# Two-block transformer: modulated FFNs, differential, recurrent, dilated and memory attention

A Trainium2 kernel in Tile, and a series of changes to it. Each change is traced through the code, then its result is given.

The kernel keeps the activations in SBUF as eight feature-major chunks and takes them through two blocks of feed-forward, pooling, attention and recurrent stages. `wblk` loads fp32 weights through `nc.sync` and splits them into high and low parts on ScalarE and VectorE, and `mac3` adds three matmuls of those parts in PSUM. Working tiles come from pools by role: `page` takes the role it is given, or else `g` for wide tiles and `hp` for tiles of at most 272 columns. `stage` closes the old pools and opens new ones, with `hp=10` in the base stage `"2"` that serves the whole second block. Semaphores are generated from the recorded accesses, and a slot passes to the next tile of its tag once all accesses of the earlier tile are done.

## The inputs

The reference program's inputs, by name, type and shape:

~~~text
x: float32 [1, 256, 1024]
c: float32 [1, 1024]
ctx: float32 [1, 256, 1024]
c_ctx: float32 [1024]
ada_w: float32 [2, 1024, 9216]
ada_b: float32 [2, 9216]
norm_g: float32 [2, 3, 1024]
ffn_w_in: float32 [2, 2, 1024, 5632]
ffn_w_out: float32 [2, 2, 2816, 1024]
pool_w: float32 [1, 4, 256, 256]
pool_scale: float32 [1, 1024]
diff_w_qkv: float32 [1, 1024, 3072]
diff_lam: float32 [1, 4, 64]
diff_subln_g: float32 [1, 128]
diff_w_o: float32 [1, 1024, 1024]
nat_w_qkv: float32 [0, 1024, 3072]
nat_b_qkv: float32 [0, 3072]
nat_rpb: float32 [0, 16, 15, 31]
nat_w_o: float32 [0, 1024, 1024]
nat_b_o: float32 [0, 1024]
final_g: float32 [1024]
mem_2: float32 [1, 256, 1024]
ffn_pre_norm_2: float32 [2, 1024]
ffn_pre_w_in_2: float32 [2, 1024, 5632]
ffn_pre_w_out_2: float32 [2, 2816, 1024]
mix_norm_2: float32 [2, 1024]
ffn_post_norm_2: float32 [2, 1024]
ffn_post_w_in_2: float32 [2, 1024, 5632]
ffn_post_w_out_2: float32 [2, 2816, 1024]
mem_norm_2: float32 [2, 1024]
mem_w_kv_2: float32 [2, 1024, 512]
mem_q_norm_2: float32 [2, 64]
mem_k_norm_2: float32 [2, 64]
a_w_in_2: float32 [1, 1024, 2816]
a_shift_mu_2: float32 [1, 2560]
a_w0_2: float32 [1, 768]
a_w_up_2: float32 [1, 64, 768]
a_a0_2: float32 [1, 768]
a_a_up_2: float32 [1, 64, 768]
a_g_up_2: float32 [1, 128, 768]
a_kk_scale_2: float32 [1, 768]
a_k_a_2: float32 [1, 768]
a_r_k_2: float32 [1, 12, 64]
a_lnx_g_2: float32 [1, 768]
a_lnx_b_2: float32 [1, 768]
a_w_out_2: float32 [1, 1024, 1024]
b_w_q_2: float32 [1, 1024, 1024]
b_q_norm_2: float32 [1, 64]
b_w_out_2: float32 [1, 512, 1024]
kv_norm_2: float32 [1024]
kv_w_2: float32 [1024, 1536]
kv_k_norm_2: float32 [64]
rel_bias_2: float32 [32, 12]
~~~

## The kernel

This version passes the check below. Parts that the changes do not touch are left out, as marked.

~~~python
import math
from contextlib import ExitStack
import concourse.bass as bass
import concourse.tile as tile
from concourse import mybir
from concourse._compat import with_exitstack
F32 = mybir.dt.float32
F32R = mybir.dt.float32r
I32 = mybir.dt.int32
AF = mybir.ActivationFunctionType
ALU = mybir.AluOpType
AX = mybir.AxisListType
PSUM = bass.MemoryType.PSUM
DRAM = bass.MemoryType.DRAM
D = 1024
NC = 8
T = 256
FF = 2816
HALF = 11
EPS = 1e-6
LNX_EPS = 64e-5
LAM_INIT = 0.8 - 0.6 * math.exp(-0.3)
CONSTS = [("ident", 128), ("blk", 128), ("blk2", 2), ("perm", 128), ("cos", 256), ("sin", 256), ("smask", 256), ("gmask", 128),
          ("lmask", 448), ("eye2", 128), ("hsel", 256)]
NCONST = sum(w for _, w in CONSTS)
MAGIC = 0x5F3759DF
class Core:
    def __init__(self, ctx, tc, a):
# ... lines 29 to 36 left out
        self.ones = self.cst.tile([128, 128], F32, name="ones")
        nc.vector.memset(self.ones, 1.0)
        self.magic = self.cst.tile([128, 1], I32, name="magic")
        nc.vector.memset(self.magic, MAGIC)
    def pool(self, name, bufs, ctx=None, **k):
        return (ctx or self.ctx).enter_context(self.tc.tile_pool(name=name, bufs=bufs, **k))
    def stage(self, name, banks, base=False, **bufs):
        for n in (1, 0) if base else (1,):
            if self.scopes[n] is not None:
                self.scopes[n].close()
                self.scopes[n] = None
        sc = self.scopes[0 if base else 1] = ExitStack()
        self.pages.update({r: self.pool(r + name, b, sc) for r, b in bufs.items()})
        self.banks.update({r: self.pool("m" + r + name, b, sc, space=PSUM) for r, b in banks.items()})
    def close(self):
        for n in (1, 0):
            self.scopes[n].close()
    def load_consts(self):
        nc = self.nc
        t = self.cst.tile([128, NCONST], F32, name="consts")
        nc.sync.dma_start(out=t, in_=self.a["consts"])
        o = 0
        for n, w in CONSTS:
            setattr(self, n, t[:, o:o + w])
            o += w
        self.vecs = self.cst.tile([128, NV], F32, name="vecs")
        nc.sync.dma_start(out=self.vecs, in_=self.a["vecs"])
    def page(self, dt=F32, name="pg", n=512, role=None):
        role = role or ("g" if n > 272 else "hp")
        return self.pages[role].tile([128, n], dt, tag=role, name=name)
    def bank(self, name, role="s"):
        return self.banks[role].tile([128, 512], F32, tag=role, name=name)
    def mm(self, name):
        return self.bank(name, "m")
    def ms(self, name):
        return self.bank(name, "s")
    def sm(self, shape, name="sm", tag=None):
        return self.smp.tile(shape, F32, tag=tag or name, name=name)
    def wblk(self, src, n):
        nc = self.nc
        raw = self.rawp.tile([128, 2048], F32, tag="raw", name="raw")
        nc.sync.dma_start(out=raw[:, :n], in_=src)
        hi = self.whp.tile([128, 2048], F32R, tag="hi", name="whi")
        lo = self.wlp.tile([128, 2048], F32R, tag="lo", name="wlo")
        h = n // 2
        for s in (slice(0, h), slice(h, n)):
            nc.scalar.copy(out=hi[:, s], in_=raw[:, s])
            nc.vector.tensor_sub(lo[:, s], raw[:, s], hi[:, s].bitcast(F32))
        return hi, lo
    def mac3(self, out, wh, wl, xh, xl, start, stop):
        mmul = self.nc.tensor.matmul
        mmul(out, lhsT=wh, rhs=xh, start=start, stop=False)
        mmul(out, lhsT=wh, rhs=xl, start=False, stop=False)
        mmul(out, lhsT=wl, rhs=xh, start=False, stop=stop)
    def split(self, hi, lo, x):
        self.nc.scalar.copy(out=hi, in_=x)
        self.nc.vector.tensor_sub(lo, x, hi.bitcast(F32))
    def scaled_split(self, hi, lo, x, col):
        self.nc.scalar.mul(out=hi, in_=x, mul=col)
        self.nc.vector.scalar_tensor_tensor(out=lo, in0=x, scalar=col, in1=hi.bitcast(F32), op0=ALU.mult, op1=ALU.subtract)
    def rsqrt(self, out, v, n):
        nc = self.nc
        y = self.sm([128, n], "rs_y")
        u = self.sm([128, n], "rs_u")
        vi, yi = v.bitcast(I32), y.bitcast(I32)
        nc.vector.tensor_scalar(out=yi, in0=vi, scalar1=1, scalar2=None, op0=ALU.logical_shift_right)
        nc.vector.tensor_sub(yi, self.magic.to_broadcast([128, n]), yi)
        for i in range(3):
            o = out if i == 2 else y
            nc.vector.scalar_tensor_tensor(out=u, in0=y, scalar=-0.5, in1=y, op0=ALU.mult, op1=ALU.mult)
            nc.vector.tensor_tensor(out=u, in0=u, in1=v, op=ALU.mult)
            nc.vector.scalar_tensor_tensor(out=o, in0=u, scalar=1.5, in1=y, op0=ALU.add, op1=ALU.mult)
    def stats(self, x, bc=True):
        nc = self.nc
        acc = self.page(name="acc", n=256)
        for k in range(NC):
            if k == 0:
                nc.scalar.square(out=acc, in_=x[k])
            else:
                q = self.page(name="sq", n=256)
                nc.scalar.square(out=q, in_=x[k])
# ... lines 118 to 123 left out
        r = self.sm([128, 2], "st_r")
        self.rsqrt(r, v, 2)
        if not bc:
            return r, None
# ... lines 128 to 135 left out
    def modulate(self, s, i, rb, A, B, xh, xl):
        nc = self.nc
        for k in range(NC):
            sl = slice(i * T, i * T + T)
            h = self.page(name="h", n=256)
            nc.vector.tensor_tensor(out=h, in0=s[k][i], in1=rb, op=ALU.mult)
            nc.vector.tensor_scalar(out=h, in0=h, scalar1=A(k), scalar2=B(k), op0=ALU.mult, op1=ALU.add)
            nc.scalar.copy(out=xh[k][:, sl], in_=h)
            nc.vector.tensor_sub(xl[k][:, sl], h, xh[k][:, sl].bitcast(F32))
    def swiglu_in(self, w, j, k0, xh, xl, gh, gl, sl):
# ... lines 146 to 157 left out
        nc.vector.tensor_sub(gl[:, sl], sg[:, :n], gh[:, sl].bitcast(F32))
    def ffn_first(self, s, x, w_in, w_out, gm, streams, post, lead=2, tail=2, fill=()):
        nc = self.nc
        norm, xh, xl = x
        full = slice(0, T * len(streams))
        parts = [slice(c, c + T) for c in streams]
        for half in range(2):
            g = {}
            def w1(j):
                g[j] = self.page(F32R, "gh"), self.page(F32R, "gl")
                return self.wblk(w_in[half * HALF + j], 2048)
            j0 = 0
            if half == 0 and len(parts) > 1:
                ws = []
                for i, sl in enumerate(parts):
                    norm(i)
                    for j in range(lead):
                        if i == 0:
                            ws.append(w1(j))
                        self.swiglu_in(ws[j], j, 0, xh, xl, *g[j], sl)
                j0 = lead
# ... lines 179 to 184 left out
            if half == 0:
                gate = self.gate_cols(*gm, f"gate{gm[0]}{gm[1]}")
            def p2(d, w, sl):
                n = sl.stop - sl.start
# ... lines 189 to 192 left out
                for i, q in enumerate(parts):
                    if q.start >= sl.start and q.stop <= sl.stop:
                        o = slice(q.start - sl.start, q.stop - sl.start)
                        nc.vector.scalar_tensor_tensor(out=s[d][i], in0=ps[:, o], scalar=gate(d, i), in1=s[d][i], op0=ALU.mult, op1=ALU.add)
            cut = NC - tail if half == 1 and len(parts) > 1 else NC
            for d in range(cut):
                if fill:
# ... lines 200 to 209 left out
    def ada_setup(self):
        nc = self.nc
        cc = self.sm([128, NC, 2], "cc")
        nc.sync.dma_start(out=cc, in_=self.a["cc"])
        self.sc = self.cst.tile([128, NC, 32], F32, name="sc")
        nc.vector.memset(self.sc, 0.0)
        nc.scalar.activation(out=self.sc[:, :, 0:2], in_=cc, func=AF.Silu)
        self.mod = [self.cst.tile([128, 72, 2], F32, name=f"mod{l}") for l in range(2)]
    def ada_steps(self, l, r):
        nc, a = self.nc, self.a
        ng = 4 if r < 4 else 2
        box = {}
        def step(k):
            if k == 0:
                box["ps"] = self.mm("adp")
            raw = self.rawp.tile([128, 2048], F32, tag="raw", name="raw")
# ... lines 226 to 242 left out
    def vec(self, name, i=0, n=1):
        o = VEC[name] + i
        return self.vecs[:, o:o + n]
    def mcol(self, l, m):
        t = self.mod[l]
        return lambda k, i: t[:, m * 8 + k, i:i + 1]
    def scale_cols(self, l, n, m, name):
        t = self.cst.tile([128, NC, 2], F32, name=name)
        g = self.vec("norm_g", (l * 3 + n) * 8, 8).rearrange("p (k o) -> p k o", o=1)
        self.nc.vector.scalar_tensor_tensor(out=t, in0=self.mod[l][:, m * 8:m * 8 + 8, :], scalar=1.0,
                                            in1=g.to_broadcast([128, NC, 2]), op0=ALU.add, op1=ALU.mult)
        return lambda k, i: t[:, k, i:i + 1]
    def gate_cols(self, l, m, name):
        t = self.cst.tile([128, NC, 2], F32, name=name)
        self.nc.vector.tensor_scalar(out=t, in0=self.mod[l][:, m * 8:m * 8 + 8, :], scalar1=0.5, scalar2=None, op0=ALU.mult)
        return lambda k, i: t[:, k, i:i + 1]
    def pool_stream(self, s, i, rb, A, B, coef):
        nc = self.nc
        par = {}
        for k in range(NC):
# ... lines 263 to 270 left out
            while half < w:
                o = self.page(name="pw", n=272)
                lo, hi = 8 - w // 2, 264 + w // 2 - 2 * half
                if 2 * half == w:
                    nc.vector.tensor_add(o[:, 8:264], cur[:, 8 - half:264 - half], cur[:, 8:264])
                else:
                    nc.vector.tensor_add(o[:, lo:hi], cur[:, lo:hi], cur[:, lo + half:hi + half])
                cur, half = o, 2 * half
# ... lines 279 to 291 left out
    def diff_attention(self, s, xh, xl, norm1, wqkv, wo, gate):
        nc = self.nc
        LI = LAM_INIT
# ... lines 295 to 302 left out
        nlam = self.cst.tile([128, 1], F32, name="nlam")
        nc.vector.tensor_sub(nlam, le[:, 1:2], le[:, 0:1])
        nc.vector.tensor_scalar(out=nlam, in0=nlam, scalar1=-LI, scalar2=None, op0=ALU.add)
        subg = self.cst.tile([128, 1], F32, name="subg")
        nc.vector.tensor_scalar(out=subg, in0=self.vec("diff_subln_g"), scalar1=1.0 - LI, scalar2=None, op0=ALU.mult)
        def rope(out, ps):
            x = self.page(name="rx", n=256, role="qt")
            nc.scalar.copy(out=x, in_=ps)
            pr = self.mm("prot")
            nc.tensor.matmul(pr[:, :T], lhsT=self.perm, rhs=x, start=True, stop=True)
            t = self.page(name="rt", n=256, role="qt")
            nc.vector.tensor_tensor(out=t, in0=pr[:, :T], in1=self.sin, op=ALU.mult)
            nc.vector.tensor_tensor(out=x, in0=x, in1=self.cos, op=ALU.mult)
            nc.vector.tensor_add(out, x, t)
        def fm(ps, w, e, sl):
            for k in range(NC):
                c = slice(k * 256 + e * 128, k * 256 + e * 128 + 128)
                self.mac3(ps, w[0][:, c], w[1][:, c], xh[k][:, sl], xl[k][:, sl], k == 0, k == NC - 1)
        def tm(ps, w, t):
            for k in range(NC):
                c = slice(k * 256, k * 256 + 256)
                sl = slice(t * 128, t * 128 + 128)
                self.mac3(ps, xh[k][:, sl], xl[k][:, sl], w[0][:, c], w[1][:, c], k == 0, k == NC - 1)
        oh = [self.page(F32R, "oh", role="oh") for _ in range(NC)]
        for b in range(4):
            q, kt, v = {}, {}, {}
            wk = self.wblk(wqkv[4 + b], 2048)
            wq = self.wblk(wqkv[b], 2048)
            wv = self.wblk(wqkv[8 + b], 2048)
            for e in range(2):
# ... lines 333 to 337 left out
                ps = self.mm("pq")
                fm(ps[:, :T], wq, e, slice(0, T))
                rope(q[e], ps[:, :T])
            for t in range(2):
# ... lines 342 to 358 left out
            for e in range(2):
                for t in range(2):
                    n = e * 2 + t
                    mx = self.sm([128, 2], "amx")
                    ex = []
                    for j in range(2):
                        ps = self.bank("psc", "a")
# ... lines 366 to 369 left out
                        nc.vector.tensor_scalar(out=nm, in0=mx[:, j:j + 1], scalar1=-0.125, scalar2=None, op0=ALU.mult)
                        x = self.page(name="ex", role="at")
                        nc.scalar.activation(out=x, in_=ps, func=AF.Exp, bias=nm, scale=0.125, accum_out=l[:, n, j:j + 1])
                        ex.append(x)
                    c = self.sm([128, 1], "ac")
                    nc.vector.reciprocal(c, l[:, n, 1:2])
                    nc.vector.scalar_tensor_tensor(out=c, in0=l[:, n, 0:1], scalar=c, in1=nlam, op0=ALU.mult, op1=ALU.mult)
                    nc.vector.scalar_tensor_tensor(out=ex[0], in0=ex[1], scalar=c, in1=ex[0], op0=ALU.mult, op1=ALU.add)
                    pt = self.bank("pat", "a")
                    for m in range(4):
                        nc.tensor.transpose(pt[:, m * 128:m * 128 + 128], ex[0][:, m * 128:m * 128 + 128], self.ident)
                    at = self.page(name="at", role="at")
                    nc.scalar.copy(out=at, in_=pt)
                    for m in range(4):
                        nc.tensor.matmul(po[:, n * 128:n * 128 + 128], lhsT=at[:, m * 128:m * 128 + 128],
                                         rhs=v[m // 2][:, (m % 2) * 256 + e * 128:(m % 2) * 256 + e * 128 + 128], start=m == 0, stop=m == 3)
            ss = self.sm([128, 4], "ass")
            junk = self.page(name="asq", role="at")
            for n in range(4):
                nc.scalar.activation(out=junk[:, n * 128:n * 128 + 128], in_=po[:, n * 128:n * 128 + 128], func=AF.Square, accum_out=ss[:, n:n + 1])
            r0 = self.sm([128, 4], "ar0")
            nc.vector.reciprocal(r0, l[:, :, 0])
            f = self.sm([128, 4], "af")
            nc.vector.tensor_tensor(out=f, in0=r0, in1=r0, op=ALU.mult)
            nc.vector.tensor_tensor(out=f, in0=f, in1=ss, op=ALU.mult)
            nc.vector.tensor_scalar(out=f, in0=f, scalar1=1.0 / 128, scalar2=EPS, op0=ALU.mult, op1=ALU.add)
            self.rsqrt(f, f, 4)
            nc.vector.tensor_tensor(out=f, in0=f, in1=r0, op=ALU.mult)
            on = self.page(name="on", role="at")
            for n in range(4):
                nc.vector.tensor_scalar(out=on[:, n * 128:n * 128 + 128], in0=po[:, n * 128:n * 128 + 128], scalar1=f[:, n:n + 1], scalar2=None, op0=ALU.mult)
            pt = self.bank("pot", "a")
            for n in range(4):
                nc.tensor.transpose(pt[:, n * 128:n * 128 + 128], on[:, n * 128:n * 128 + 128], self.ident)
            for e in range(2):
                o = oh[2 * b + e]
                self.scaled_split(o[:, 0:T], o[:, T:2 * T], pt[:, e * 256:e * 256 + 256], subg)
        for b in range(4):
            w = self.wblk(wo[b], 2048)
# ... lines 409 to 415 left out
    def first_block(self, s):
        nc, a = self.nc, self.a
        def run(steps):
            for f in steps:
                f()
        w_in = lambda l, n: a["ffn_w_in"][l * 2 + n]
        w_out = lambda l, n: a["ffn_w_out"][l * 2 + n]
        st = {}
        ffn = lambda n: self.stage("ffn" + n, dict(f=4), g=24)
        ffn("1")
        run(self.ada_steps(0, 0))
# ... lines 427 to 430 left out
        def mod_norm(l, n, m, x, name):
            A = self.scale_cols(l, n, m + 1, name)
            B = self.mcol(l, m)
            return lambda i: self.modulate(s, i, st[i][1], lambda k: A(k, i), lambda k: B(k, i), *x)
        def parts():
            return [self.page(F32R, "xh", role="x") for _ in range(NC)], [self.page(F32R, "xl", role="x") for _ in range(NC)]
        def post(i):
            st[i] = self.stats([t[i] for t in s])
        for l in range(2):
            fill = rest if l == 0 else []
            x = parts()
            self.ffn_first(s, (mod_norm(l, 0, 0, x, f"A{l}0"), *x), w_in(l, 0), w_out(l, 0), (l, 2), (0, T), post, fill=fill)
            run(fill)
            if l == 0:
# ... lines 445 to 448 left out
                A = self.scale_cols(0, 1, 4, "A01")
                co = self.cst.tile([128, NC, 2], F32, name="pco")
                nc.vector.tensor_tensor(out=co, in0=self.mod[0][:, 40:48, :],
                                        in1=self.vec("pool_scale", 0, 8).rearrange("p (k o) -> p k o", o=1).to_broadcast([128, NC, 2]), op=ALU.mult)
                def mix(i):
                    self.pool_stream(s, i, st[i][1], A, self.mcol(0, 3), lambda k, i: co[:, k, i:i + 1])
                    post(i)
                x = parts()
                inner = mod_norm(0, 2, 6, x, "A02")
                def norm(i):
                    mix(i)
                    inner(i)
                self.ffn_first(s, (norm, *x), w_in(0, 1), w_out(0, 1), (0, 8), (0, T), post, fill=nxt)
                run(nxt)
            else:
                x = parts()
                norm = mod_norm(1, 1, 3, x, "A11")
                norm(0)
                self.stage("att", dict(a=4), oh=8, pr=8, at=6, qt=8)
                self.diff_attention(s, *x, lambda: norm(1), a["diff_w_qkv"], a["diff_w_o"], self.mcol(1, 5))
                post(0)
# ... lines 470 to 472 left out
        for k in range(NC):
            nc.vector.tensor_tensor(out=s[k][0], in0=s[k][0], in1=st[0][1], op=ALU.mult)
            nc.vector.tensor_scalar(out=s[k][0], in0=s[k][0], scalar1=self.vec("final_g", k), scalar2=None, op0=ALU.mult)
    def gained(self, s, gain):
        out = []
        for k in range(NC):
            p = self.page(F32R, "xg", role="x")
            self.scaled_split(p[:, 0:T], p[:, T:2 * T], s[k], gain(k))
            out.append((p[:, 0:T], p[:, T:2 * T]))
        return out
    def fm(self, ps, w, e, x, n=NC, wc=256):
        for k in range(n):
            c = slice(k * wc + e * 128, k * wc + e * 128 + 128)
            self.mac3(ps, w[0][:, c], w[1][:, c], *x[k], k == 0, k == n - 1)
    def tm(self, ps, w, t, x):
        for k in range(NC):
            c = slice(k * 256, k * 256 + 256)
            xt = [q[:, t * 128:t * 128 + 128] for q in x[k]]
            self.mac3(ps, *xt, w[0][:, c], w[1][:, c], k == 0, k == NC - 1)
    def ffn_second(self, s, gain, w_in, w_out, before=None):
        nc = self.nc
        x = self.gained(s, gain)
        rb = self.stats(s)[1]
        g = []
        for j in range(2 * HALF):
# ... lines 498 to 506 left out
            p = self.page(F32R, "g2")
            g.append((p[:, 0:T], p[:, T:2 * T]))
            self.split(*g[j], m)
        for d in range(NC):
# ... lines 511 to 517 left out
    def head_kv(self, x, r, w, nb, role):
        nc = self.nc
        ks, vs = [], []
        for b in range(2 * nb):
            wb = self.wblk(w[b], 2048)
            ps = self.mm("pkv")
            for t in range(2):
                self.tm(ps[:, t * T:t * T + T], wb, t, x)
            o = self.page(name="kvv", role=role if b >= nb else None)
            for t in range(2):
                nc.scalar.mul(out=o[:, t * T:t * T + T], in_=ps[:, t * T:t * T + T], mul=r[:, t:t + 1])
            if b >= nb:
                vs.append(o)
                continue
            sq = self.page(name="kvs")
            nc.scalar.square(out=sq, in_=o)
            ss = self.sm([128, 8], "kss")
            nc.vector.reduce_sum(ss, sq.rearrange("p (h d) -> p h d", d=64), axis=AX.X)
            nc.vector.tensor_scalar(out=ss, in0=ss, scalar1=1.0 / 64, scalar2=EPS, op0=ALU.mult, op1=ALU.add)
            self.rsqrt(ss, ss, 8)
            nc.vector.tensor_tensor(out=o.rearrange("p (h d) -> p h d", d=64), in0=o.rearrange("p (h d) -> p h d", d=64),
                                    in1=ss.rearrange("p (h o) -> p h o", o=1).to_broadcast([128, 8, 64]), op=ALU.mult)
            pt = self.ms("pkt")
            for e in range(2):
                for t in range(2):
                    nc.tensor.transpose(pt[:, e * T + t * 128:e * T + t * 128 + 128], o[:, t * T + e * 128:t * T + e * 128 + 128], self.ident)
            kt = self.page(name="kvt", role=role)
            nc.scalar.copy(out=kt, in_=pt)
            ks.append(kt)
        return ks, vs
    def query(self, ps, gain, ss, i, role):
        nc = self.nc
        q = self.page(name="qz", n=256, role=role)
        nc.scalar.mul(out=q, in_=ps, mul=gain)
        sq = self.page(name="qs", n=256)
        nc.scalar.square(out=sq, in_=ps)
        for t in range(2):
            nc.tensor.matmul(ss[:, t, 2 * i:2 * i + 2], lhsT=sq[:, t * 128:t * 128 + 128], rhs=self.blk2, start=True, stop=True)
        return q
    def query_scale(self, ss, r, n, name):
        nc = self.nc
        rr = self.sm([128, 2], "qrr")
        nc.vector.tensor_tensor(out=rr, in0=r, in1=r, op=ALU.mult)
        v = self.sm([128, 2, n], name + "v")
        for t in range(2):
            nc.vector.tensor_scalar(out=v[:, t, :], in0=ss[:, t, :], scalar1=rr[:, t:t + 1], scalar2=1.0 / 64, op0=ALU.mult, op1=ALU.mult)
        nc.vector.tensor_scalar(out=v, in0=v, scalar1=EPS, scalar2=None, op0=ALU.add)
        f = v.rearrange("p t n -> p (t n)")
        self.rsqrt(f, f, 2 * n)
        for t in range(2):
            nc.vector.tensor_scalar(out=v[:, t, :], in0=v[:, t, :], scalar1=r[:, t:t + 1], scalar2=0.125, op0=ALU.mult, op1=ALU.mult)
        return v
# ... lines 570 to 582 left out
    def mem_attention(self, q, sc, kv, out, role, bank):
        nc = self.nc
        kt, v = kv[0][0], kv[1][0]
        po = self.ms("mpo")
        l = self.sm([128, 8], "ml")
        for h in range(4):
            pr = slice(64 * (h % 2), 64 * (h % 2) + 64)
            ps = self.bank("mps", bank)
            for t in range(2):
                nc.tensor.matmul(ps[:, t * T:t * T + T], lhsT=q[h // 2][pr, t * 128:t * 128 + 128], rhs=kt[pr, (h // 2) * T:(h // 2) * T + T], start=True, stop=True)
            mx = self.sm([128, 2], "mmx")
            nc.vector.reduce_max(mx, ps.rearrange("p (t k) -> p t k", t=2), axis=AX.X)
            nc.vector.scalar_tensor_tensor(out=mx, in0=mx, scalar=-1.0, in1=sc[:, :, h], op0=ALU.mult, op1=ALU.mult)
            ex = self.page(name="mex", role=role)
            for t in range(2):
                nc.scalar.activation(out=ex[:, t * T:t * T + T], in_=ps[:, t * T:t * T + T], func=AF.Exp, bias=mx[:, t:t + 1], scale=sc[:, t, h:h + 1], accum_out=l[:, t * 4 + h:t * 4 + h + 1])
            pt = self.bank("mpt", bank)
            for m in range(2):
                for t in range(2):
                    nc.tensor.transpose(pt[:, m * T + t * 128:m * T + t * 128 + 128], ex[:, t * T + m * 128:t * T + m * 128 + 128], self.ident)
            et = self.page(name="met", role=role)
            nc.scalar.copy(out=et, in_=pt)
            for t in range(2):
                o = po[:, (t * 4 + h) * 64:(t * 4 + h) * 64 + 64]
                for m in range(2):
                    nc.tensor.matmul(o, lhsT=et[:, m * T + t * 128:m * T + t * 128 + 128], rhs=v[:, m * T + h * 64:m * T + h * 64 + 64], start=m == 0, stop=m == 1)
        self.attend_out(po, l, out, role)
    def project_out(self, s, w, y, n):
        nc = self.nc
        for b in range(4):
            wb = self.wblk(w[b], n * 256)
            for e in range(2):
                ps = self.mm("pwo")
                self.fm(ps[:, :T], wb, e, y, n)
                d = 2 * b + e
                nc.vector.tensor_tensor(out=s[d], in0=ps[:, :T], in1=s[d], op=ALU.add)
    def rwkv_mix(self, s, kv, y):
        nc, a = self.nc, self.a
        x = self.gained(s, lambda k: self.vec("mix_norm", k))
        r, rb = self.stats(s)
        lora = [self.page(name="lora", role="lora") for _ in range(3)]
        for i in range(3):
            nc.sync.dma_start(out=lora[i], in_=a["lora"][:, i * 512:i * 512 + 512])
        up = lambda c: lora[c // 4][:, (c % 4) * 128:(c % 4) * 128 + 128]
        wa0 = self.sm([128, 12], "wa0")
        nc.vector.tensor_scalar(out=wa0, in0=self.vec("a_w0", 0, 12), scalar1=0.5, scalar2=None, op0=ALU.mult)
        mu1 = self.sm([128, 20], "mu1")
        nc.vector.tensor_scalar(out=mu1, in0=self.vec("a_shift_mu", 0, 20), scalar1=-1.0, scalar2=1.0, op0=ALU.mult, op1=ALU.add)
        w_in = a["a_w_in"]
        def project(c, wb):
            ps = self.mm("prw")
            self.fm(ps[:, :T], wb, c % 2, x)
            return ps
        def shifted(c, wb):
            ps = project(c, wb)
            p = self.page(name="sh", n=260, role="pj")
            nc.vector.tensor_tensor(out=p[:, 4:260], in0=ps[:, :T], in1=rb, op=ALU.mult)
            nc.gpsimd.memset(p[:, 3:4], 0.0)
            o = self.page(name="pj", n=256, role="pj")
            nc.scalar.mul(out=o, in_=p[:, 4:260], mul=mu1[:, c:c + 1])
            nc.vector.scalar_tensor_tensor(out=o, in0=p[:, 3:259], scalar=self.vec("a_shift_mu", c), in1=o, op0=ALU.mult, op1=ALU.add)
            return o
        wb = self.wblk(w_in[9], 2048)
        wa, gl = shifted(18, wb), shifted(19, wb)
        nc.scalar.activation(out=wa[0:64, :], in_=wa[0:64, :], func=AF.Tanh)
        nc.scalar.activation(out=gl, in_=gl, func=AF.Tanh, scale=0.5)
        nc.vector.tensor_scalar(out=gl, in0=gl, scalar1=1.0, scalar2=0.5, op0=ALU.add, op1=ALU.mult)
        for q in range(3):
            wk = self.wblk(w_in[3 + q], 2048)
            wr = self.wblk(w_in[q], 2048)
            wv = self.wblk(w_in[6 + q], 2048)
            raw = {}
            for c in (2 * q, 2 * q + 1):
                raw[c] = shifted(6 + c, wk), shifted(c, wr), shifted(12 + c, wv)
            for c in (2 * q, 2 * q + 1):
                self.rwkv_pair(c, *raw[c], wa, gl, wa0, up, y)
        wq = self.wblk(w_in[10], 2048)
        ssq = self.ms("ssq")
        sq3 = ssq[:, 0:8].rearrange("p (t n) -> p t n", t=2)
        gain = self.query_gain("mem_q_norm", "mem_k_norm", 0)
        qz = [self.query(project(20 + e, wq)[:, :T], gain, sq3, e, "pj") for e in range(2)]
        sc = self.query_scale(sq3, r, 4, "mq")
        self.mem_attention(qz, sc, kv, y[6:8], "x", "m")
    def rwkv_pair(self, c, k0, r0, v0, wa, gl, wa0, up, y):
        nc = self.nc
        mm = nc.tensor.matmul
        H = [slice(0, 64), slice(64, 128)]
        E0 = math.exp(-0.5)
        v4 = lambda t: t.rearrange("p (n i) -> p n i", n=4)
        x4 = lambda t: t.rearrange("p (x n i) -> p x n i", x=2, n=4)
        hp = lambda name, role="rw": v4(self.page(name=name, n=256, role=role))
        bc = lambda m: m.rearrange("p (o i) -> p o i", o=1).to_broadcast([128, 4, 64])
        sel = lambda t: (lambda h, n: t[h, n, :])
        tt = nc.vector.tensor_tensor
        stt = nc.vector.scalar_tensor_tensor
        I = lambda h, n: self.ident[h, h]
        def grid(ps, *terms):
            for x, (lt, rh) in enumerate(terms):
                for n in range(4):
                    for h in H:
                        mm(ps[h, x * T + n * 64:x * T + n * 64 + 64], lhsT=lt(h, n), rhs=rh(h, n), start=True, stop=True)
        kk = self.page(name="kk", n=256, role="rw")
        nc.scalar.mul(out=kk, in_=k0, mul=self.vec("a_kk_scale", c))
        sq = self.page(name="ksq", n=256, role="rw")
        nc.scalar.square(out=sq, in_=kk)
        ks = self.ms("ssk")
        for t in range(2):
            mm(ks[:, 2 * t:2 * t + 2], lhsT=sq[:, t * 128:t * 128 + 128], rhs=self.blk2, start=True, stop=True)
        rn = self.sm([128, 4], "krn")
        nc.vector.tensor_scalar(out=rn, in0=ks[:, 0:4], scalar1=1e-24, scalar2=None, op0=ALU.max)
        self.rsqrt(rn, rn, 4)
        pt = self.ms("rnt")
        for t in range(2):
            nc.tensor.transpose(pt[0:2, t * 128:t * 128 + 128], rn[:, t * 2:t * 2 + 2], self.ident)
        rt = self.page(name="rnr", n=256, role="rw")
        nc.scalar.copy(out=rt[0:2, :], in_=pt[0:2, 0:T])
        sg = self.page(name="sgm", role="sg")
        for i in range(2):
            pz = self.ms("pz")
            mm(pz[:, 0:T], lhsT=up(c)[H[i], :], rhs=wa[H[i], :], start=True, stop=True)
            nc.scalar.activation(out=sg[:, i * T:i * T + T], in_=pz[:, 0:T], func=AF.Tanh, scale=0.5, bias=wa0[:, 6 * i + c:6 * i + c + 1])
        nc.vector.tensor_scalar(out=sg, in0=sg, scalar1=1.0, scalar2=0.5, op0=ALU.add, op1=ALU.mult)
        cs, aa = sg[:, 0:T], sg[:, T:2 * T]
        nc.vector.tensor_tensor_scan(cs, self.smask, cs, 0.0, ALU.mult, ALU.add)
        P = self.page(name="P", n=260, role="rw").rearrange("p (n i) -> p n i", n=4)
# ... lines 708 to 715 left out
        tt(out=kk, in0=kk, in1=pb[:, 0:T], op=ALU.mult)
        al, rh, b, k = hp("al"), hp("rh"), hp("bb"), hp("kb")
        stt(out=al, in0=v4(kk), scalar=-1.0, in1=P[:, :, 0:64], op0=ALU.mult, op1=ALU.mult)
        nc.gpsimd.tensor_tensor(out=rh, in0=v4(r0), in1=P[:, :, 1:65], op=ALU.mult)
        tt(out=kk, in0=kk, in1=aa, op=ALU.mult)
        tt(out=b, in0=v4(kk), in1=pinv, op=ALU.mult)
# ... lines 722 to 724 left out
        A, R, B, K = sel(al), sel(rh), sel(b), sel(k)
        px = self.ms("pgx")
        grid(px, (B, A), (A, B))
        X = hp("X")
# ... lines 729 to 734 left out
        grid(pm, (K, A), (B, R))
        m2, n1, n2, vt, bt, kt = hp("m2"), hp("n1"), hp("n2"), hp("vt"), hp("bt"), hp("kt")
        tt(out=m2, in0=v4(pm[:, 0:T]), in1=bc(self.gmask[:, 0:64]), op=ALU.mult)
        tt(out=n1, in0=v4(pm[:, T:2 * T]), in1=bc(self.gmask[:, 64:128]), op=ALU.mult)
# ... lines 739 to 743 left out
        grid(pk, (B, I), (K, I))
        nc.scalar.copy(out=bt, in_=v4(pk[:, 0:T]))
        nc.scalar.copy(out=kt, in_=v4(pk[:, T:2 * T]))
        M2, N1, N2, V, BT, KT = sel(m2), sel(n1), sel(n2), sel(vt), sel(bt), sel(kt)
        stt(out=k0, in0=r0, scalar=self.vec("a_r_k", c), in1=k0, op0=ALU.mult, op1=ALU.mult)
        pg = self.ms("pbv")
# ... lines 750 to 752 left out
        for lv in range(1, 6):
# ... lines 754 to 756 left out
            T_, Q_ = sel(t4[:, 0]), sel(t4[:, 1])
# ... lines 758 to 762 left out
            if lv < 5:
# ... lines 764 to 766 left out
                tq = nt
            else:
                grid(pd, (Q_, sel(z)))
                tf = hp("tt", "lv")
                tt(out=tf, in0=v4(pd[:, 0:T]), in1=t4[:, 0], op=ALU.add)
        TT = sel(tf)
# ... lines 773 to 775 left out
        for n in range(4):
# ... lines 777 to 788 left out
            if n < 3:
# ... lines 790 to 794 left out
                if st is not None:
                    tt(out=ns, in0=ps, in1=st, op=ALU.add)
                nc.vector.tensor_scalar(out=ns, in0=ps if st is None else ns, scalar1=pc[:, n:n + 1], scalar2=None, op0=ALU.mult)
            py = p1("pyy")
            for h in H:
# ... lines 800 to 803 left out
            nc.scalar.copy(out=yt[:, n], in_=py)
            st = ns
        col = lambda t: t.rearrange("p (g o) -> p g o", o=1).to_broadcast([128, 4, 64])
        mean = self.sm([128, 4], "ymn")
        nc.vector.reduce_sum(mean, yt, axis=AX.X)
        nc.vector.tensor_scalar(out=mean, in0=mean, scalar1=1.0 / 64, scalar2=None, op0=ALU.mult)
        tt(out=yt, in0=yt, in1=col(mean), op=ALU.subtract)
        sq = hp("ysq", "yt")
        nc.scalar.square(out=sq, in_=yt)
        var = self.sm([128, 4], "yvr")
        nc.vector.reduce_sum(var, sq, axis=AX.X)
        nc.vector.tensor_scalar(out=var, in0=var, scalar1=1.0 / 64, scalar2=LNX_EPS, op0=ALU.mult, op1=ALU.add)
        self.rsqrt(var, var, 4)
        tt(out=yt, in0=yt, in1=col(var), op=ALU.mult)
        pf = self.bank("pyf", "c")
        grid(pf, (sel(yt), I))
        mm(pf[:, T:2 * T], lhsT=up(6 + c), rhs=gl, start=True, stop=True)
        o = self.page(name="yo", n=256, role="yo")
        nc.scalar.activation(out=o, in_=pf[:, 0:T], func=AF.Identity, scale=self.vec("a_lnx_g", c), bias=self.vec("a_lnx_b", c))
        tt(out=o, in0=o, in1=bv, op=ALU.add)
        tt(out=o, in0=o, in1=pf[:, T:2 * T], op=ALU.mult)
        self.split(*y[c], o)
    def memory_kv(self, l):
        nc = self.nc
        ms = [self.page(name="mem") for _ in range(4)]
        for i in range(4):
            nc.sync.dma_start(out=ms[i], in_=self.a["mem"][:, 2 * i:2 * i + 2, :])
        mk = [ms[k // 2][:, (k % 2) * T:(k % 2) * T + T] for k in range(NC)]
        x = self.gained(mk, lambda k: self.vec("mem_norm", l * 8 + k))
        r, _ = self.stats(mk, bc=False)
        return self.head_kv(x, r, self.a["mem_w_kv"][l], 1, "mkv")
    def query_gain(self, q, k, l):
        g = self.sm([128, 1], "qg")
        self.nc.vector.tensor_tensor(out=g, in0=self.vec(q, l), in1=self.vec(k, l), op=ALU.mult)
        return g
    def shared_kv(self, s):
        x = self.gained(s, lambda k: self.vec("kv_norm", k))
        r, _ = self.stats(s, bc=False)
        return self.head_kv(x, r, self.a["kv_w"], 3, "dkv")
    def bias_setup(self):
        nc, a = self.nc, self.a
        L = 383
        oh = self.page(name="oneh", n=384)
        rel = self.sm([32, 12], "rel")
        ok = self.page(name="okm", n=384)
        ng = self.page(name="ngm", n=384)
        nc.sync.dma_start(out=oh[0:32, :], in_=a["onehot"])
        nc.sync.dma_start(out=rel, in_=a["rel_bias"])
        nc.sync.dma_start(out=ok[0:12, 0:L], in_=a["okm"])
        nc.sync.dma_start(out=ng[0:12, 0:L], in_=a["ngm"])
        ps = self.ms("pbias")
        nc.tensor.matmul(ps[0:12, 0:384], lhsT=rel, rhs=oh[0:32, 0:384], start=True, stop=True)
        nc.vector.tensor_tensor(out=ok[0:12, 0:L], in0=ps[0:12, 0:L], in1=ok[0:12, 0:L], op=ALU.mult)
        nc.vector.tensor_tensor(out=ok[0:12, 0:L], in0=ok[0:12, 0:L], in1=ng[0:12, 0:L], op=ALU.add)
        self.skew = self.drp.tile([12, 128, L], F32, name="skew")
        nc.sync.dma_start(out=self.skew, in_=ok[0:12, 0:L].rearrange("p (o l) -> p o l", o=1).to_broadcast([12, 128, L]))
    def dil_mix(self, s, kv, mkv, y):
        nc, a = self.nc, self.a
        x = self.gained(s, lambda k: self.vec("mix_norm", 8 + k))
        r, _ = self.stats(s, bc=False)
        ssq = self.ms("ssd")
        s3 = ssq[:, 0:32].rearrange("p (t n) -> p t n", t=2)
        gd = self.query_gain("b_q_norm", "kv_k_norm", 0)
        gm = self.query_gain("mem_q_norm", "mem_k_norm", 1)
        q = []
        for b in range(4):
            w = self.wblk(a["b_w_q"][b], 2048)
            for e in range(2):
                ps = self.mm("pbq")
                self.fm(ps[:, :T], w, e, x)
                q.append(self.query(ps[:, :T], gd if b < 3 else gm, s3, 2 * b + e, "q"))
        sc = self.query_scale(s3, r, 16, "dq")
        po = self.ms("dpo")
        l = self.sm([128, 8], "dl")
        flat = self.skew.rearrange("h c l -> (h c l)")
        for hh in range(4):
            bt = [self.page(name="bt", n=256, role="bt") for _ in range(3)]
            for g in range(3):
                h = 4 * g + hh
                o = h * 128 * 383 + 127
                src = flat[o:o + 128 * 382].rearrange("(p c) -> p c", c=382)[:, 0:256]
                nc.sync.dma_start(out=bt[g], in_=src)
            for t in range(2):
                n = 128 * (t + 1)
                ex = [self.page(name="dx", n=256, role="dx") for _ in range(3)]
                mx = self.sm([128, 3], "dmx")
                for g in range(3):
                    c, pr = g * 2 + hh // 2, slice(64 * (hh % 2), 64 * (hh % 2) + 64)
                    ps = self.bank("dps", "f")
                    nc.tensor.matmul(ps[:, 0:n], lhsT=q[c][pr, t * 128:t * 128 + 128], rhs=kv[0][g][pr, (hh // 2) * T:(hh // 2) * T + n], start=True, stop=True)
                    h = 4 * g + hh
                    nc.vector.scalar_tensor_tensor(out=ex[g][:, 0:n], in0=ps[:, 0:n], scalar=sc[:, t, h:h + 1], in1=bt[g][:, 256 - n:256], op0=ALU.mult, op1=ALU.add)
                    nc.vector.reduce_max(mx[:, g:g + 1], ex[g][:, 0:n], axis=AX.X)
                m1 = self.sm([128, 1], "dm1")
                nc.vector.reduce_max(m1, mx, axis=AX.X)
                nc.vector.tensor_scalar(out=m1, in0=m1, scalar1=-1.0, scalar2=None, op0=ALU.mult)
                lg = self.sm([128, 3], "dlg")
                for g in range(3):
                    nc.scalar.activation(out=ex[g][:, 0:n], in_=ex[g][:, 0:n], func=AF.Exp, bias=m1, accum_out=lg[:, g:g + 1])
                nc.vector.reduce_sum(l[:, t * 4 + hh:t * 4 + hh + 1], lg, axis=AX.X)
                o = po[:, (t * 4 + hh) * 64:(t * 4 + hh) * 64 + 64]
                for m in range(t + 1):
                    pt = self.bank("dpt", "f")
                    for g in range(3):
                        nc.tensor.transpose(pt[:, g * 128:g * 128 + 128], ex[g][:, m * 128:m * 128 + 128], self.ident)
                    et = self.page(name="det")
                    nc.scalar.copy(out=et[:, 0:384], in_=pt[:, 0:384])
# ... lines 911 to 914 left out
    def second_block(self, s):
        a = self.a
        def parts(n, role):
            p = [self.page(F32R, "ym", role=role) for _ in range(n)]
            return [(t[:, 0:T], t[:, T:2 * T]) for t in p]
        g = lambda n, l: lambda k: self.vec(n, l * 8 + k)
        pre = lambda l: self.ffn_second(s, g("ffn_pre_norm", l), a["pre_w_in"][l], a["pre_w_out"][l])
        post = lambda l: self.ffn_second(s, g("ffn_post_norm", l), a["post_w_in"][l], a["post_w_out"][l])
        self.stage("2", dict(m=2, s=2), base=True, x=8, hp=10, mkv=2)
        self.stage("ffn3", dict(f=4), g=28)
        mkv = self.memory_kv(0)
        pre(0)
        self.stage("rwkv", dict(l=2, c=2), y=8, lora=3, tq=3, yt=3, sg=1, pj=10, rw=35, lv=5, yo=2)
        y = parts(8, "y")
        self.rwkv_mix(s, mkv, y)
        self.project_out(s, a["a_w_out"], y, 8)
        self.stage("ffn4", dict(f=4), g=25, dkv=6, q=8, bt=4, dx=6)
        post(0)
        self.bias_setup()
        kv = self.shared_kv(s)
        mkv = self.memory_kv(1)
        pre(1)
        y = parts(4, "g")
        self.dil_mix(s, kv, mkv, y)
        self.project_out(s, a["b_w_out"], y, 4)
        post(1)
VECS = [("norm_g", 48), ("ada_b", 144), ("pool_scale", 8), ("final_g", 8), ("diff_subln_g", 1), ("diff_lam", 4),
        ("ffn_pre_norm", 16), ("mix_norm", 16), ("ffn_post_norm", 16), ("mem_norm", 16), ("kv_norm", 8),
        ("mem_q_norm", 2), ("mem_k_norm", 2), ("b_q_norm", 1), ("kv_k_norm", 1), ("a_shift_mu", 20),
        ("a_w0", 6), ("a_a0", 6), ("a_kk_scale", 6), ("a_k_a", 6), ("a_r_k", 6), ("a_lnx_g", 6), ("a_lnx_b", 6)]
VEC, NV = {}, 0
# ... lines 946 to 949 left out
def model_kernel(ctx, tc, a, out):
    nc = tc.nc
    with tc.manual_schedule(engines={mybir.EngineType.SP}):
        c = Core(ctx, tc, a)
        c.load_consts()
        sx = c.res.tile([128, NC, T], F32, name="sx")
        c.stage("1", dict(m=2, s=2), base=True, x=16, hp=12)
        sc = c.pool("sctx", 1, c.scopes[0]).tile([128, NC, T], F32, name="sc")
        nc.sync.dma_start(out=sx, in_=a["x"])
# ... lines 959 to 969 left out
    def cols(v):
        return np.ascontiguousarray(v.reshape(-1, 128).T)
    def blocks(w, n=256):
        k, m = w.shape
        return np.ascontiguousarray(w.reshape(k // 128, 128, m // n, n).transpose(2, 1, 0, 3).reshape(m // n, 128, -1))
    def pairs(w):
        return np.ascontiguousarray(w.reshape(8, 128, 2, 22, 128).transpose(3, 1, 0, 2, 4).reshape(22, 128, 2048))
    def halves(w):
        return np.ascontiguousarray(w.reshape(2, 11, 128, 8, 128).transpose(0, 3, 2, 1, 4).reshape(16, 128, 1408))
    def fmaj(x):
        return np.ascontiguousarray(x.reshape(256, 8, 128).transpose(2, 1, 0))
# ... lines 981 to 1008 left out
def _constants():
# ... lines 1010 to 1017 left out
    for m in range(128):
        if m % 32 < 16:
            perm[m + 16, m] = -1
        else:
            perm[m - 16, m] = 1
    c["perm"] = perm
# ... lines 1024 to 1057 left out
def kernel(**inputs):
# ... lines 1059 to 1063 left out
    a = {n: nc.dram_tensor("in_" + n, v.shape, mybir.dt.from_np(v.dtype), kind="ExternalInput").ap() for n, v in arrays.items()}
    out = nc.dram_tensor("out_0", (128, NC, T), F32, kind="ExternalOutput").ap()
# ... lines 1066 to 1071 left out
~~~

## The check

Each version is built for the chip and then run in the instruction-level simulator with its race detector on. The run must end, and the outputs must be finite and agree with the reference within bounds. A version can fail by a data race (a PSUM bank conflict among them), a semaphore race, a deadlock, NaN or inf, wrong values, a read of memory that it has not written, or a refusal by the build. The simulator fills memory that was never written with NaN and refuses most reads of bytes that still belong to an earlier tile. Tile gives a tile its slot at its first write; tiles of one tag take their slots in the order in which the code first writes them, while other ready work may be reordered; a deadlock over slots is found when the kernel is built.

## Change 1, to the kernel above

This one passes the check and is taken as given; a later change starts from it.

~~~diff
--- before.py
+++ after.py
@@ -94,10 +94,10 @@
     def scaled_split(self, hi, lo, x, col):
         self.nc.scalar.mul(out=hi, in_=x, mul=col)
         self.nc.vector.scalar_tensor_tensor(out=lo, in0=x, scalar=col, in1=hi.bitcast(F32), op0=ALU.mult, op1=ALU.subtract)
-    def rsqrt(self, out, v, n):
-        nc = self.nc
-        y = self.sm([128, n], "rs_y")
-        u = self.sm([128, n], "rs_u")
+    def rsqrt(self, out, v, n, tag="rs"):
+        nc = self.nc
+        y = self.sm([128, n], tag + "_y")
+        u = self.sm([128, n], tag + "_u")
         vi, yi = v.bitcast(I32), y.bitcast(I32)
         nc.vector.tensor_scalar(out=yi, in0=vi, scalar1=1, scalar2=None, op0=ALU.logical_shift_right)
         nc.vector.tensor_sub(yi, self.magic.to_broadcast([128, n]), yi)
@@ -393,7 +393,7 @@
             nc.vector.tensor_tensor(out=f, in0=r0, in1=r0, op=ALU.mult)
             nc.vector.tensor_tensor(out=f, in0=f, in1=ss, op=ALU.mult)
             nc.vector.tensor_scalar(out=f, in0=f, scalar1=1.0 / 128, scalar2=EPS, op0=ALU.mult, op1=ALU.add)
-            self.rsqrt(f, f, 4)
+            self.rsqrt(f, f, 4, "ra")
             nc.vector.tensor_tensor(out=f, in0=f, in1=r0, op=ALU.mult)
             on = self.page(name="on", role="at")
             for n in range(4):
@@ -534,7 +534,7 @@
             ss = self.sm([128, 8], "kss")
             nc.vector.reduce_sum(ss, sq.rearrange("p (h d) -> p h d", d=64), axis=AX.X)
             nc.vector.tensor_scalar(out=ss, in0=ss, scalar1=1.0 / 64, scalar2=EPS, op0=ALU.mult, op1=ALU.add)
-            self.rsqrt(ss, ss, 8)
+            self.rsqrt(ss, ss, 8, "rh")
             nc.vector.tensor_tensor(out=o.rearrange("p (h d) -> p h d", d=64), in0=o.rearrange("p (h d) -> p h d", d=64),
                                     in1=ss.rearrange("p (h o) -> p h o", o=1).to_broadcast([128, 8, 64]), op=ALU.mult)
             pt = self.ms("pkt")
@@ -690,7 +690,7 @@
             mm(ks[:, 2 * t:2 * t + 2], lhsT=sq[:, t * 128:t * 128 + 128], rhs=self.blk2, start=True, stop=True)
         rn = self.sm([128, 4], "krn")
         nc.vector.tensor_scalar(out=rn, in0=ks[:, 0:4], scalar1=1e-24, scalar2=None, op0=ALU.max)
-        self.rsqrt(rn, rn, 4)
+        self.rsqrt(rn, rn, 4, "rk")
         pt = self.ms("rnt")
         for t in range(2):
             nc.tensor.transpose(pt[0:2, t * 128:t * 128 + 128], rn[:, t * 2:t * 2 + 2], self.ident)
@@ -813,7 +813,7 @@
         var = self.sm([128, 4], "yvr")
         nc.vector.reduce_sum(var, sq, axis=AX.X)
         nc.vector.tensor_scalar(out=var, in0=var, scalar1=1.0 / 64, scalar2=LNX_EPS, op0=ALU.mult, op1=ALU.add)
-        self.rsqrt(var, var, 4)
+        self.rsqrt(var, var, 4, "rv")
         tt(out=yt, in0=yt, in1=col(var), op=ALU.mult)
         pf = self.bank("pyf", "c")
         grid(pf, (sel(yt), I))
~~~

## Change 2, to the kernel above

~~~diff
--- before.py
+++ after.py
@@ -885,7 +885,7 @@
                 nc.sync.dma_start(out=bt[g], in_=src)
             for t in range(2):
                 n = 128 * (t + 1)
-                ex = [self.page(name="dx", n=256, role="dx") for _ in range(3)]
+                ex = [self.page(name="dx", n=256) for _ in range(3)]
                 mx = self.sm([128, 3], "dmx")
                 for g in range(3):
                     c, pr = g * 2 + hh // 2, slice(64 * (hh % 2), 64 * (hh % 2) + 64)
~~~

The change takes the three `ex` tiles of `dil_mix` from the default `hp` role instead of the `dx` role. Two things are to be checked: whether the ten `hp` slots of the base stage can hold three `ex` tiles together with every other `hp` tile live at that point, and whether the transposes read only columns of `ex` that were written for the current `n`.

In `dil_mix`, `hp` also serves the tiles of `stats`, whose `r` goes into `sc`, and one `qs` tile per `query`, read by two matmuls into `ss`. All are first written ahead of the `hh` loop, and none waits for an `ex` tile. `qz` and `bt` have their own roles. One pass of `t` needs three `ex` tiles together, because `m1` is the maximum over all three `g` before any `func=AF.Exp` runs.

Slots of a tag go in code order, so one pass owns its three before the next takes any. The transposes into `dpt` free them, and `dpt` stands ahead of the next pass's `dps` in the order of the four `f` banks. Three passes come to nine of ten slots, so no pass starves.

With `n = 128 * (t + 1)`, the `scalar_tensor_tensor` writes `ex[g][:, 0:n]` and the `Exp` rewrites the same columns. The transposes run `for m in range(t + 1)`: columns 0 to 127 at `t = 0`, 0 to 255 at `t = 1`. Both equal `0:n`, so no unwritten column is read.

Verdict: it passes the check.

Result: the version passed the check.

## Change 3, on top of change 2

~~~diff
--- before.py
+++ after.py
@@ -545,9 +545,9 @@
             nc.scalar.copy(out=kt, in_=pt)
             ks.append(kt)
         return ks, vs
-    def query(self, ps, gain, ss, i, role):
-        nc = self.nc
-        q = self.page(name="qz", n=256, role=role)
+    def query(self, ps, gain, ss, i):
+        nc = self.nc
+        q = self.page(name="qz", n=256)
         nc.scalar.mul(out=q, in_=ps, mul=gain)
         sq = self.page(name="qs", n=256)
         nc.scalar.square(out=sq, in_=ps)
@@ -660,7 +660,7 @@
         ssq = self.ms("ssq")
         sq3 = ssq[:, 0:8].rearrange("p (t n) -> p t n", t=2)
         gain = self.query_gain("mem_q_norm", "mem_k_norm", 0)
-        qz = [self.query(project(20 + e, wq)[:, :T], gain, sq3, e, "pj") for e in range(2)]
+        qz = [self.query(project(20 + e, wq)[:, :T], gain, sq3, e) for e in range(2)]
         sc = self.query_scale(sq3, r, 4, "mq")
         self.mem_attention(qz, sc, kv, y[6:8], "x", "m")
     def rwkv_pair(self, c, k0, r0, v0, wa, gl, wa0, up, y):
@@ -871,13 +871,13 @@
             for e in range(2):
                 ps = self.mm("pbq")
                 self.fm(ps[:, :T], w, e, x)
-                q.append(self.query(ps[:, :T], gd if b < 3 else gm, s3, 2 * b + e, "q"))
+                q.append(self.query(ps[:, :T], gd if b < 3 else gm, s3, 2 * b + e))
         sc = self.query_scale(s3, r, 16, "dq")
         po = self.ms("dpo")
         l = self.sm([128, 8], "dl")
         flat = self.skew.rearrange("h c l -> (h c l)")
         for hh in range(4):
-            bt = [self.page(name="bt", n=256, role="bt") for _ in range(3)]
+            bt = [self.page(name="bt", n=256) for _ in range(3)]
             for g in range(3):
                 h = 4 * g + hh
                 o = h * 128 * 383 + 127
@@ -928,7 +928,7 @@
         y = parts(8, "y")
         self.rwkv_mix(s, mkv, y)
         self.project_out(s, a["a_w_out"], y, 8)
-        self.stage("ffn4", dict(f=4), g=25, dkv=6, q=8, bt=4, dx=6)
+        self.stage("ffn4", dict(f=4), g=28, dkv=6)
         post(0)
         self.bias_setup()
         kv = self.shared_kv(s)
~~~

The change takes the `qz` tiles of `query` and the `bt` tiles of `dil_mix` from `hp`, drops the `q`, `bt` and `dx` pools, and raises `g` to 28. Two things are to be checked: whether the pools of stage `ffn4` fit in SBUF with `g=28`, and whether the ten `hp` slots can hold all `qz`, `bt` and `ex` tiles that `dil_mix` keeps live together.

A page of `n=256` takes 1,024 bytes per partition and one of `n=512` takes 2,048. In the version it starts from, `q=8` and `bt=4` hold 12,288 bytes; three more `g` slots add 6,144. `hp` keeps ten slots, and its new tiles all have `n=256`. Stage `ffn4` shrinks and fits.

`query` runs eight times ahead of the `hh` loop, and each `qz` now takes an `hp` slot. Between `q.append` and the loads stand only `query_scale`, `po`, `l` and `flat`, so all reads come later: `q[0]`, `q[2]`, `q[4]` serve through `hh = 1`, `q[1]`, `q[3]`, `q[5]` through `hh = 3`, and the `gm` pair is the memory query. Eight `qz` with `bt[0]` and `bt[1]` fill ten slots. The load `nc.sync.dma_start(out=bt[g], in_=src)` of `bt[2]` waits.

`bt[0]` is freed by reads that write `ex[0]`, and `ex[0]` stands behind `bt[2]` in `hp` order. The six loop `qz` tiles are freed by the same passes. None of these slots can come free, and even without the `gm` pair the six loop queries, three `bt` and three `ex` ask for twelve.

Verdict: it deadlocks.

Result: the version deadlocked.

~~~text
DeadlockException: Deadlock detected!
Tile bt_25292 (needed by I-25295, InstDMACopy from kernel.py::885) is waiting for a slot of tag 'hp' of pool 'hp2' (bufs=10); all of that tag's slots are held by bt_25290, bt_25291, qz_25020, qz_25051, qz_25090, qz_25121, qz_25160, qz_25191, qz_25230, qz_25261.
If the tiles on a line above must be live at the same time, raise bufs= for their tag or give some of them another tag.
  line 1066, in kernel: with tile.TileContext(nc) as tc:
~~~

## Change 4, on top of change 1

~~~diff
--- before.py
+++ after.py
@@ -877,7 +877,7 @@
         l = self.sm([128, 8], "dl")
         flat = self.skew.rearrange("h c l -> (h c l)")
         for hh in range(4):
-            bt = [self.page(name="bt", n=256, role="bt") for _ in range(3)]
+            bt = [self.page(name="bt", n=256) for _ in range(3)]
             for g in range(3):
                 h = 4 * g + hh
                 o = h * 128 * 383 + 127
~~~

The change takes the three `bt` tiles of each `hh` pass in `dil_mix` from the default `hp` role instead of the `bt` role. Two things are to be checked: whether the ten `hp` slots can hold the `bt` tiles beside every other live `hp` tile, and whether each `hp` slot that a `bt` load on `nc.sync` waits for is freed without needing a later DMA of that queue.

In the version it starts from, `qz` uses role `q` and `ex` uses role `dx`. The `hp` tiles of `dil_mix` ahead of the loop are those of `stats`, whose `r` feeds `sc`, and one `qs` per `query`, read by two matmuls into `ss`. None of them waits for a `bt` tile. The loop then writes three `bt` tiles in each of four passes, twelve in all. One pass needs three together, so ten slots hold passes 0 to 2 and one tile of pass 3.

Only the last two loads therefore wait for other `bt` tiles, those of `hh = 0`. These are freed by six `scalar_tensor_tensor` reads, three for each `t`. The reads need `q`, `kv` and `sc`, whose loads stand earlier on `nc.sync`, and six `ex` outputs, for which `dx=6` has exactly six slots. The `dps` banks they read come from `f` in code order and are given back by the same reads. The `qs` tiles need only `wblk` loads issued ahead of the loop. No slot waits for a later DMA, so the queue moves on.

Verdict: it passes the check.

Result: the version passed the check.

## Change 5, on top of change 2

~~~diff
--- before.py
+++ after.py
@@ -545,9 +545,9 @@
             nc.scalar.copy(out=kt, in_=pt)
             ks.append(kt)
         return ks, vs
-    def query(self, ps, gain, ss, i, role):
-        nc = self.nc
-        q = self.page(name="qz", n=256, role=role)
+    def query(self, ps, gain, ss, i):
+        nc = self.nc
+        q = self.page(name="qz", n=256)
         nc.scalar.mul(out=q, in_=ps, mul=gain)
         sq = self.page(name="qs", n=256)
         nc.scalar.square(out=sq, in_=ps)
@@ -660,7 +660,7 @@
         ssq = self.ms("ssq")
         sq3 = ssq[:, 0:8].rearrange("p (t n) -> p t n", t=2)
         gain = self.query_gain("mem_q_norm", "mem_k_norm", 0)
-        qz = [self.query(project(20 + e, wq)[:, :T], gain, sq3, e, "pj") for e in range(2)]
+        qz = [self.query(project(20 + e, wq)[:, :T], gain, sq3, e) for e in range(2)]
         sc = self.query_scale(sq3, r, 4, "mq")
         self.mem_attention(qz, sc, kv, y[6:8], "x", "m")
     def rwkv_pair(self, c, k0, r0, v0, wa, gl, wa0, up, y):
@@ -871,13 +871,13 @@
             for e in range(2):
                 ps = self.mm("pbq")
                 self.fm(ps[:, :T], w, e, x)
-                q.append(self.query(ps[:, :T], gd if b < 3 else gm, s3, 2 * b + e, "q"))
+                q.append(self.query(ps[:, :T], gd if b < 3 else gm, s3, 2 * b + e))
         sc = self.query_scale(s3, r, 16, "dq")
         po = self.ms("dpo")
         l = self.sm([128, 8], "dl")
         flat = self.skew.rearrange("h c l -> (h c l)")
         for hh in range(4):
-            bt = [self.page(name="bt", n=256, role="bt") for _ in range(3)]
+            bt = [self.page(name="bt", n=256) for _ in range(3)]
             for g in range(3):
                 h = 4 * g + hh
                 o = h * 128 * 383 + 127
~~~

The change removes the `role` argument of `query` and takes its `qz` tiles, and the `bt` tiles of `dil_mix`, from `hp`, leaving the stage sizes as they are. Two things are to be checked: whether both `qz` tiles of `rwkv_mix` keep their `hp` slots until `mem_attention` has read them, and whether the ten `hp` slots can hold all `qz`, `bt` and `ex` tiles live together in `dil_mix`.

`rwkv_mix` calls `query` for `e` in 0 and 1, and `hp` belongs to the base stage `"2"`, open through stage `rwkv`. Two `qz` and two `qs` are four of ten slots, and `mem_attention` takes `mex` and `met` from role `x`. A slot is given back only after the last access, here the `mps` matmul reading `q[h // 2]`. This place holds.

In `dil_mix`, `query` runs eight times before the first `bt` load, six times with `gd` and twice with `gm`. `c = g * 2 + hh // 2` keeps `q[0]`, `q[2]`, `q[4]` in use through `hh = 1` and `q[1]`, `q[3]`, `q[5]` through `hh = 3`; the `gm` pair waits as the memory query. The pools `q=8` and `bt=4` stand unused. Eight `qz`, `bt[0]` and `bt[1]` make ten, so `bt[2]` finds no slot.

Freeing `bt[0]` takes the `scalar_tensor_tensor` that first writes `ex[0]`, also an `hp` tile and later in order than `bt[2]`. Without it no pass of `hh` completes, and none of the six loop `qz` is released; with three `bt` and three `ex` they ask for twelve slots even without the `gm` pair. `bt[2]` waits for tiles that wait for `bt[2]`.

Verdict: it deadlocks.

Result: the version deadlocked.

~~~text
DeadlockException: Deadlock detected!
Tile bt_25301 (needed by I-25304, InstDMACopy from kernel.py::885) is waiting for a slot of tag 'hp' of pool 'hp2' (bufs=10); all of that tag's slots are held by bt_25299, bt_25300, qz_25029, qz_25060, qz_25099, qz_25130, qz_25169, qz_25200, qz_25239, qz_25270.
If the tiles on a line above must be live at the same time, raise bufs= for their tag or give some of them another tag.
  line 1066, in kernel: with tile.TileContext(nc) as tc:
~~~
